# A change to a kernel

A Trainium2 kernel in raw Bass. Each change is traced through the code before it is run; then its result is given, and at the end why.

## The inputs

From the reference program:

~~~python
D_MODEL = 2048
BATCH = 1
SEQ = 256
DEPTH = 1
CTX_LEN = 256
GRID_W = 64
MIX_WIDTH = D_MODEL
MLSTM_HEAD_DIM = 128
MLSTM_HEADS = (MIX_WIDTH // 2) // MLSTM_HEAD_DIM
MLSTM_WIDTH = MLSTM_HEADS * MLSTM_HEAD_DIM
MLSTM_CHUNK = 128
DIFF_V_DIM = 128
DIFF_QK_DIM = DIFF_V_DIM // 2
DIFF_HEADS = (MIX_WIDTH - MLSTM_WIDTH) // DIFF_V_DIM
DIFF_WIDTH = DIFF_HEADS * DIFF_V_DIM
ROPE_FREQS = DIFF_QK_DIM // 4
ROPE_BASE = 10000.0
Q_BLOCK = 128
D_FF = 5632
CONV_W = 3
N_MOD = 6
EPS = 1e-6
OFF_MQ = 0
OFF_MK = MLSTM_WIDTH
OFF_MV = 2 * MLSTM_WIDTH
OFF_MO = 3 * MLSTM_WIDTH
OFF_MG = 4 * MLSTM_WIDTH
OFF_DQ = OFF_MG + 4 * MLSTM_HEADS
OFF_DK = OFF_DQ + DIFF_HEADS * 2 * DIFF_QK_DIM
OFF_DV = OFF_DK + DIFF_HEADS * 2 * DIFF_QK_DIM
IN_COLS = OFF_DV + DIFF_WIDTH
S5_WIDTH = D_MODEL // 4
S5_GROUP = 16
S5_GROUPS = S5_WIDTH // S5_GROUP
S5_STATE = 64
LRU_WIDTH = 3 * D_MODEL // 4
LRU_HEADS = 12
LRU_HEAD_DIM = LRU_WIDTH // LRU_HEADS
CONV_WIDTH = 4
LRU_C = 8.0
MOE_GROUPS = 4
def setup_inputs(seed=0):
    out = dict(first_inputs(seed))
    for name, value in second_inputs(seed + 1).items():
        if name != "x":
            out[name + "_2"] = value
    return out
def setup_inputs(seed=0):
    import zlib
    import numpy as np
    out = dict(_drawn_inputs(seed))
    spreads = {}
    factors = {'conv_qk_b': 19.947,
     'lambda_q1': 200.0,
     'conv_ffn_b': 3.16,
     'norm_mix_w_2': 2.921,
     'b_gate_2': 5.722,
     's5_lam_re_2': 200.0,
     's5_b_re_2': 2.706,
     's5_b_im_2': 2.87,
     's5_c_re_2': 2.853,
     's5_c_im_2': 3.734,
     's5_b_glu_2': 40.933,
     'lru_b_a_2': 26.463,
     'lru_b_x_2': 6.161,
     'b_router_group_2': 39.132,
     'b_router_expert_2': 35.013,
     'norm_final_w_2': 21.508,
     'lambda_q2': 2.678,
     'norm_ffn_w_2': 8.0}
    for name, (base, spread) in spreads.items():
        noise = np.random.default_rng([zlib.crc32(name.encode()), seed]).standard_normal(out[name].shape)
        drawn = base * np.exp(spread * noise) if base else spread * noise
        out[name] = __import__('jax').numpy.asarray(drawn.astype(out[name].dtype))
    for name, factor in factors.items():
        out[name] = (out[name] * factor).astype(out[name].dtype)
    return out
~~~

## The kernel

This version passes the check below. Parts that the changes do not touch are left out, as marked.

~~~python
import math
from contextlib import ExitStack
import numpy as np
import concourse.bass as bass
from concourse import mybir
F32 = mybir.dt.float32
F32R = mybir.dt.float32r
ALU = mybir.AluOpType
ACT = mybir.ActivationFunctionType
AX = mybir.AxisListType
P = 128
D = 2048
KT = D // P
T = 256
TT = T // P
NB = 512
# ... lines 17 to 28 left out
RING = 4
SLOT_K = 4
# ... lines 31 to 38 left out
for _name, _n in COLS:
# ... lines 40 to 42 left out
C_ID, C_REV, C_MF, C_MB, C_ROT, C_PAIR, C_IOTA, C_ROW = 0, 128, 256, 384, 512, 640, 642, 658
# ... lines 44 to 48 left out
N_CONST, N_CONST_ALL = 663, C_PLACE + N_WIN * P
def shape_constants():
# ... lines 51 to 73 left out
    cst[:, C_ROW:C_ROW + N_WIN] = places.reshape(N_WIN, P).T
    cst[:, C_PLACE:C_PLACE + N_WIN * P] = places
# ... lines 76 to 83 stand in the diff
CONV = ("a1", "free", "a2", "d2")
ROWS, ROWS_ADDED = ("free", "d1", "a2", "d2"), ("free", "a1", "d1", "a2", "d2")
GEMMS = [Gemm("mod", MOD_FIRST, 4),
         Gemm("mk", 2, 4, 1, CONV), Gemm("mv", 2, 4), Gemm("dk", 2, 4), Gemm("dv", 2, 4),
# ... lines 88 to 91 left out
for _i, (_f, _n) in enumerate(FFN_PARTS):
# ... lines 93 to 101 left out
GEMMS += [Gemm("moe_up03", 8, 8, 2, MOE), Gemm("moe_down03", 4, 8)]
for _i in (1, 2):
# ... lines 104 to 111 stand in the diff
    if _n < 56:
        _x = 4 + _n // 2
        _at = (SUMMED[_x // 8], _x % 8)
# ... lines 115 to 126 stand in the diff
        SUM_PLACE[_n] = len(RING_ORDER)
        RING_ORDER.append(("sum", _n))
_block, _ring, _stage, RING_AT = 0, [0] * RING, {}, []
# ... lines 130 to 135 stand in the diff
        _stage[_s] = _stage.get(_s, 0) + _g.blocks
    _block += _g.blocks
for _g, _next in zip(GEMMS, GEMMS[1:] + [None]):
    _g.next = _next
KB = 1024
TWO_PI = 6.2831845
APPLY = {"h1": 0, "mix": 8, "ffn": 12, "mix2": 16, "lru": 20, "merged": 24, "moe": 28}
class Steps:
    def __init__(self, eng, sem):
        self.eng, self.sem, self.n, self.dyn = eng, sem, 0, 0
    def __call__(self, ins):
        ins.then_inc(self.sem, 1)
        self.n += 1
        self.eng.wait_ge(self.sem, self.dyn + self.n)
def program(nc, A):
    ctx = ExitStack()
    base = (nc.sbuf_base + 63) // 64 * 64
    def at(name, shape, off, dt=F32):
        return nc.alloc_sbuf_tensor_at(name, shape, dt, offset=base + off)
    sem_of = {}
    def sem(name):
        if name not in sem_of:
            sem_of[name] = ctx.enter_context(nc.semaphore(name))
        return sem_of[name]
    with ctx:
        RAW = at("w_raw", [P, RING, SLOT_K, NB], 0)
        WHI = at("w_hi", [P, 2, SLOT_K, NB], 32 * KB, F32R)
        WLO = at("w_lo", [P, 2, SLOT_K, NB], 48 * KB, F32R)
        A0, B0 = 64 * KB, 128 * KB
# ... lines 165 to 186 left out
        ALO = at("act_lo", [P, KT, T], A0 + 48 * KB, F32R)
        XIN = at("x_in", [P, 2, KT, T], B0)
# ... lines 189 to 195 stand in the diff
        LAMP = at("lambda_products", [P, 2, 64], B0 + 63 * KB + 512)
        MK = at("m_k", [P, HEADS, 2, T], B0)
        MV = at("m_v", [P, 4, HEADS, 129], B0 + 16 * KB)
        DK = at("d_k", [P, HEADS, 2, T], B0 + 16 * KB + 16512)
        DV = at("d_v", [P, 4, HEADS, P], B0 + 32 * KB + 16512)
        KTH = at("k_tanh", [P, 4, 2, T], B0 + 32 * KB + 16512)
# ... lines 202 to 208 stand in the diff
        X = at("x_res", [P, KT, T], B0)
        XF = at("x_features", [P, KT, T], B0 + 16 * KB)
# ... lines 211 to 288 left out
        CST = small("consts", [P, N_CONST])
# ... lines 290 to 303 left out
        PICKG = small("gate_picks", [64, 32])
        C4X = small("c_exact", [P, KT, 4])
# ... lines 306 to 319 left out
        PS = ctx.enter_context(nc.psum_tensor("acc", [P, 8 * NB], F32))
# ... lines 321 to 323 left out
        ring_in = [sem(f"ring_in{r}") for r in range(RING)]
        hi_done = sem("hi_done")
        lo_done = sem("lo_done")
        slot_used = sem("slot_used")
# ... lines 328 to 337 stand in the diff
            return i * n if not isinstance(i, int) or i else 0
        def place_of(g, c):
            return PLACE_OF[(g.name, c)]
        def main_of(g, c):
# ... lines 342 to 349 stand in the diff
            eng.wait_ge(stage_sem[st], mult(i, 2) + (g.base.get(st, 0) + b + 1 + (2 if st == "free" else 0)))
        def all_free(eng, g):
            wait_stage(eng, "free", g, 0, g.blocks - 1)
        def to_hi(act, g, i, c):
            at_ = place_of(g, c)
            r, par = at_ % RING, main_of(g, c) % 2
            act.wait_ge(ring_in[r], mult(i, 16 * g.dmas * (2 * g.slots // RING)) + RING_AT[at_])
# ... lines 357 to 370 stand in the diff
            dve.tensor_tensor(WLO[:, par, h1], RAW[:, r, h1], WHI[:, par, h1].bitcast(F32), ALU.subtract)\
               .then_inc(lo_done, 1)
            if g.name in SUMMED and c % g.slots == g.slots - 1:
                w = 2 * SUMMED.index(g.name) + c // g.slots
                if w:
                    mod_sums_out(dve, w - 1)
# ... lines 377 to 382 left out
        def mod_sums_out(dve, w):
# ... lines 384 to 386 left out
            dve.tensor_tensor(MODC[:, 4 * MOD_FIRST + c0:4 * MOD_FIRST + c0 + n, 0], PS[:, at_:at_ + n],
                              col("b_mod", 4 * MOD_FIRST + c0, n), ALU.add).then_inc(sem("mod_rest"), 1)
        def mod_sum(dve, n):
            mb, q, at_ = n // 4, n % 4, SUM_PLACE[n]
            acc = MACC[:, mb % 2]
            dve.wait_ge(ring_in[at_ % RING], RING_AT[at_])
            if q == 0 and mb >= 2:
                dve.wait_ge(sem("mod_sums_read"), (mb + 1) // 2)
            for k in range(SLOT_K):
                w, s = RAW[:, at_ % RING, k], CS[:, SLOT_K * q + k:SLOT_K * q + k + 1]
# ... lines 397 to 399 left out
                    ins = dve.scalar_tensor_tensor(acc, w, s, acc, ALU.mult, ALU.add)
# ... lines 401 to 407 stand in the diff
            n, s = g.blocks, g.slots
            def work(i, b, prev):
                todo = list(stages)
                for q in range(s):
                    if b > 0 or q >= ahead(g):
                        conv(eng, g, i, b * s + q)
# ... lines 414 to 446 left out
        def narrow(b, half=0):
# ... lines 448 to 483 left out
        def bank(n, m=NB):
            return PS[:, n * NB:n * NB + m]
        sq_done, ss_done, rec_done, rb_done = sem("sq_done"), sem("ss_done"), sem("rec_done"), sem("rb_done")
# ... lines 487 to 489 left out
        def _(sp):
            def src(g):
# ... lines 492 to 523 left out
                if name[:6] == "moe_up":
# ... lines 525 to 538 stand in the diff
                  .then_inc(ring_in[place % RING], 16)
# ... lines 540 to 548 stand in the diff
                        sp.dma_start(RAW[:, r, :, at0:at0 + n],
                                     v[:, bass.ds(row, 1), :, bass.ds(c0, n)]
                                     .rearrange("p q k n -> p (q k) n")).then_inc(ring_in[r], 16)
                    elif not isinstance(row, int):
                        sp.dma_start(RAW[:, r, :, at0:at0 + n], v[:, bass.ds(row, 1), :, c0:c0 + n]
                                     .rearrange("p q k n -> p (q k) n")).then_inc(ring_in[r], 16)
                    else:
                        sp.dma_start(RAW[:, r, :, at0:at0 + n],
                                     v[:, row, :, bass.ds(c0, n)]).then_inc(ring_in[r], 16)
            sp.dma_start(XIN[:, 0], A["xT"].rearrange("p (k t) -> p k t", k=KT)).then_inc(sem("x_in"), 16)
            sp.dma_start(XIN[:, 1], A["ctxT"].rearrange("p (k t) -> p k t", k=KT)).then_inc(sem("x_in"), 16)
# ... lines 560 to 566 left out
            for g in GEMMS[GEMMS.index(G["mo"]):]:
                if g.name == "moe_up03":
                    sp.wait_ge(sem("order"), 1)
# ... lines 570 to 581 left out
            for ch in range(4):
                sp.wait_ge(sem("out_ready"), ch + 1)
                sp.dma_start(A["out"].rearrange("p (k t) -> p k t", k=KT)[:, 4 * ch:4 * ch + 4],
                             OUTB[:, 4 * ch:4 * ch + 4]).then_inc(sem("stored"), 16)
            sp.wait_ge(sem("stored"), 64)
        @block.gpsimd
        def _(pool):
            pool.dma_start(COL[:], A["cols"]).then_inc(sem("cols_in"), 16)
            pool.dma_start(CST[:], A["consts"][:, 0:N_CONST]).then_inc(sem("tables_in"), 16)
# ... lines 591 to 593 left out
            pool.dma_start(WG[:], A["w_gates"].rearrange("p (k n) -> p k n", k=KT)).then_inc(sem("wg_in"), 16)
# ... lines 595 to 644 left out
        def _(act):
            def out_squares(ch, half=0):
# ... lines 647 to 650 left out
                act.activation(SQ[:, ch % 2, n * half:n * half + n], X[:, 4 * ch + n * half:4 * ch + n * half + n], ACT.Square)\
                   .then_inc(sq_done, 1)
# ... lines 653 to 656 left out
            def nothing(*_):
                pass
# ... lines 659 to 685 stand in the diff
                act.wait_ge(sem("x_normed"), ch + 1)
                if ch >= 2:
                    act.wait_ge(hlo_ready, ch - 1)
                for j in range(4):
                    k = 4 * (ch // 2) + j
                    last = act.activation(TMPW[:, s, j], XIN[:, s, k, :], ACT.Identity,
                                          scale=SCALES[:, s, k:k + 1], bias=MODC[:, k, s:s + 1])
                last.then_inc(sem("h1_values"), 1)
            def h1_high(ch):
                k4 = slice(4 * (ch // 2), 4 * (ch // 2) + 4)
                act.wait_ge(sem("h1_values"), ch + 1)
                act.activation(H1HI[:, ch % 2, k4], TMPW[:, ch % 2], ACT.Copy).then_inc(hhi_ready, 1)
            def h1_direct(ch):
                act.wait_ge(sem("h1_scales"), ch // 2 + 1)
                act.wait_ge(sem("x_normed"), ch + 1)
                for k in range(4 * (ch // 2), 4 * (ch // 2) + 4):
# ... lines 702 to 717 stand in the diff
                    act.wait_ge(sem("gate_pe"), 1)
                    act.activation(GALL[:], PS[0:8 * HEADS, 6 * NB:7 * NB], ACT.Copy).then_inc(sem("gate_act"), 1)
# ... lines 720 to 750 left out
                       .then_inc(stage_sem["free"], 1)
# ... lines 752 to 759 left out
            def num_copy(h):
                for d in range(2):
# ... lines 762 to 764 left out
                    act.activation(STAT[:, 0:16].rearrange("p (d u h) -> p d u h", d=2, u=2)[:, d, :, h % 4],
                                   ps[:, :, 128], ACT.Copy).then_inc(sem("m_num"), 1)
            def m_root(half):
                act.wait_ge(sem("t_var"), half + 1)
                act.activation(STAT[:, 16:24], STAT[:, 16:24], ACT.Sqrt).then_inc(sem("t_root"), 1)
# ... lines 770 to 881 left out
                    squares(ps[:, 0], 0, 0).then_inc(stage_sem["free"], 1)
# ... lines 883 to 918 left out
                        last.then_inc(sem("h1_values"), 1)
                        act.wait_ge(sem("h1_values"), 7 + ch + 1)
# ... lines 921 to 980 left out
                                           .then_inc(stage_sem["free"], 1))]
# ... lines 982 to 991 left out
                act.activation(U5[:], narrow(g.b0 + b), ACT.Copy).then_inc(stage_sem["free"], 1)
# ... lines 993 to 1058 left out
                last.then_inc(stage_sem["free"], 1)
# ... lines 1060 to 1069 left out
                    last.then_inc(stage_sem["free"], 1)
                return [s1]
            def split_mixer(c):
                if c < 4:
                    act.wait_ge(sem("s5_out"), 1)
                    k4 = slice(4 * ((c + 1) % 4), 4 * ((c + 1) % 4) + 4)
# ... lines 1076 to 1119 left out
            act.activation(STAT[:, 10:12], STAT[:, 8:10], ACT.Sqrt).then_inc(sem("t_root"), 1)
# ... lines 1121 to 1126 left out
            def packed_hi(ch):
                act.wait_ge(sem("pack_values"), ch + 1)
                act.activation(PK3[:, 8 * ch:8 * ch + 8, 0:PACK], PKT[:, ch], ACT.Copy).then_inc(sem("sorted_hi"), 1)
# ... lines 1130 to 1136 left out
            def tanh_03(g, i, b):
                act.wait_ge(slot_used, mult(i, 2 * g.slots) + (main_of(g, (b + 1) * g.slots - 2) + 1 + 2))
# ... lines 1139 to 1141 left out
                act.activation(S3[:], pack_bank(b), ACT.Copy).then_inc(stage_sem["a2"], 1)
            def act_hi_03(g, i, b):
                wait_stage(act, "mt", g, i, b)
                act.activation(AHI[:, bass.ds(mult(i, 4) + 2 * b, 2)], bank(5).rearrange("p (j t) -> p j t", j=2), ACT.Copy)
                act.activation(TH3[:], bank(7, P), ACT.Tanh, scale=0.5).then_inc(stage_sem["a3"], 1)
            def y_hi_03(g, i, b):
# ... lines 1148 to 1150 left out
                act.activation(YHI[:], pack_bank(b), ACT.Copy).then_inc(sem("y_hi"), 1)
# ... lines 1152 to 1159 left out
            def y_hi(r):
                def s1(g, i, b):
                    wait_block(act, g, i, b)
                    act.wait_ge(sem("y_used"), 4 * r + b)
                    act.activation(YHI[:], halves_of(g.b0 + b, 1)[:, 0], ACT.Copy).then_inc(sem("y_hi"), 1)
# ... lines 1165 to 1176 left out
            for r in (1, 2):
# ... lines 1178 to 1190 left out
                feed(act, to_hi, G[f"moe_down{r}"], [y_hi(r)], beside=beside_down)
# ... lines 1192 to 1194 left out
            act.wait_ge(rec_done, 2)
            act.activation(STAT[:, 8:10], STAT[:, 0:2], ACT.Sqrt).then_inc(rb_done, 1)
            out_scaled(3)
# ... lines 1198 to 1204 stand in the diff
                dve.wait_ge(ss_done, KT)
                rb = RBW[:].rearrange("p s t -> p (s t)")
                st(dve.tensor_scalar(rb, bank(7), 1.0 / D, EPS, ALU.mult, ALU.add))
                dve.reciprocal(rb, rb).then_inc(rec_done, 1)
# ... lines 1209 to 1224 left out
            def last_rows(n, g):
                ps = rows_of(g, 3)
                wait_block(dve, g, 0, 3)
                if n:
# ... lines 1229 to 1232 left out
                    dve.sem_inc(stage_sem["free"], 1)
                    dve.sem_inc(stage_sem["a1"], 1)
# ... lines 1235 to 1242 left out
                dve.sem_inc(stage_sem["d1"], 1)
# ... lines 1244 to 1291 left out
            st(dve.scalar_tensor_tensor(C4F[:, 0:2], C4F[:, 0:2], 1.0, cc, ALU.add, ALU.mult))
            dve.tensor_scalar(C4F[:, 2:4], C4F[:, 0:2], 0.5, None, ALU.mult).then_inc(sem("start_dve"), 1)
            dve.wait_ge(sem("start_dve"), 1)
            st(dve.tensor_copy(CS[:], C4F[:, 2]))
# ... lines 1296 to 1306 stand in the diff
            dve.wait_ge(sem("start_act"), 2)
            st(dve.tensor_tensor(LAM[:, 4:5], LAM[:, 2:3], LAM[:, 3:4], ALU.subtract))
            dve.tensor_scalar(LAM[:, 5:6], LAM[:, 4:5], 0.2, -1.0, ALU.add, ALU.mult)
            for dst, name, n in ((0, "b_gate2", 32), (32, "b_glu", 4), (36, "lru_b_a", 12), (48, "lru_b_x", 12)):
# ... lines 1311 to 1328 stand in the diff
                    last = dve.tensor_tensor(MODC[:, k4], PS[:, at_:at_ + 8].rearrange("p (k v) -> p k v", v=2),
                                             col("b_mod", 16 * half + 4 * n, 4).unsqueeze(2).broadcast_to([P, 4, 2]), ALU.add)
                st(last)
                for v in range(2):
                    last = dve.scalar_tensor_tensor(SCALES[:, v, 4 * n:4 * n + 4], MODC[:, 16 + 4 * n:20 + 4 * n, v], 1.0,
                                                    col("g_pre_mix", 4 * n, 4), ALU.add, ALU.mult)
                last.then_inc(sem("h1_scales"), 1)
            def h1_values(ch):
                s = ch % 2
                dve.wait_ge(sem("h1_scales"), ch // 2 + 1)
                dve.wait_ge(sem("x_normed"), ch + 1)
                for j in range(4):
                    k = 4 * (ch // 2) + j
                    last = dve.tensor_scalar(TMPW[:, s, j], XIN[:, s, k, :], SCALES[:, s, k:k + 1],
                                             MODC[:, k, s:s + 1], ALU.mult, ALU.add)
                st(last)
            def h1_low(ch):
                k4 = slice(4 * (ch // 2), 4 * (ch // 2) + 4)
# ... lines 1347 to 1363 stand in the diff
            def gate_steps(c):
                if c == 4:
                    dve.wait_ge(sem("gate_pe"), 2)
                    dve.wait_ge(sem("tables_in"), 64)
# ... lines 1368 to 1417 left out
                    last.then_inc(stage_sem["free"], 1)
# ... lines 1419 to 1440 left out
            def scales_and_maxima():
# ... lines 1442 to 1449 left out
                dve.tensor_tensor(NEGML[:], NEGM[:], NEGMP[0:HEADS].bitcast(F32), ALU.subtract).then_inc(sem("rounded"), 1)
# ... lines 1451 to 1593 left out
            def mixed_lo(ch):
                k4 = slice(4 * ch, 4 * ch + 4)
# ... lines 1596 to 1619 left out
                       .then_inc(stage_sem["free"], 1)
# ... lines 1621 to 1646 left out
                dve.tensor_tensor(YT[:, b], rows_of(g, b), YT[:, b], ALU.add).then_inc(stage_sem["free"], 1)
# ... lines 1648 to 1729 left out
            def s5_table(step):
                n = step // 3
                if 0 <= n < 2 * S5_TILES:
                    kt, v, tab = n // 2, n % 2, TAB[:, n % 2]
                    k4 = slice(4 * kt, 4 * kt + 4)
# ... lines 1735 to 1772 left out
                last.then_inc(stage_sem["free"], 1)
# ... lines 1774 to 1779 left out
                   .then_inc(stage_sem["free"], 1)
# ... lines 1781 to 1868 left out
            def split_mixer(c):
                if c < 4:
                    k4 = slice(4 * ((c + 1) % 4), 4 * ((c + 1) % 4) + 4)
# ... lines 1872 to 1884 left out
                    last.then_inc(stage_sem["free"], 1)
# ... lines 1886 to 1939 left out
                                             ALU.mult, ALU.add).then_inc(stage_sem["free"], 1)
# ... lines 1941 to 1945 left out
                    dve.sem_inc(stage_sem["free"], 1)
# ... lines 1947 to 2073 left out
                dve.tensor_scalar(DG[:], II[:], SHARE[:, WINDOW[3], e8], None, ALU.mult).then_inc(stage_sem["free"], 1)
# ... lines 2075 to 2084 left out
            def y_lo_03(g, i, b):
                dve.wait_ge(sem("y_hi"), b + 1)
                dve.tensor_tensor(YLO[:], pack_bank(b), YHI[:].bitcast(F32), ALU.subtract).then_inc(sem("y_lo"), 1)
# ... lines 2088 to 2090 left out
                dve.tensor_tensor(x, narrow(g.b0 + b), x, ALU.add).then_inc(stage_sem["free"], 1)
# ... lines 2092 to 2098 left out
                       .then_inc(stage_sem["free"], 1)
# ... lines 2100 to 2109 left out
                       .then_inc(stage_sem["free"], 1)
# ... lines 2111 to 2118 left out
            def add_last(half):
                dve.wait_ge(sem("y_used"), 12 + half)
                x = X[:, 12 + 2 * half:14 + 2 * half]
                dve.tensor_tensor(x, bank(6 + half).rearrange("p (j t) -> p j t", j=2), x, ALU.add).then_inc(sem("x_back"), 1)
# ... lines 2123 to 2165 left out
            dve.reciprocal(STAT[:, 0:2], STAT[:, 0:2]).then_inc(rec_done, 1)
# ... lines 2167 to 2173 left out
        def _(pe):
            pe.sem_inc(slot_used, 2)
            pe.sem_inc(used_first, 2)
            pe.sem_inc(stage_sem["free"], 2)
            ident = CST[:, C_ID:C_ID + P]
            def slot(g, i, b, q, products, within=None):
                c = b * g.slots + q
                par = main_of(g, c) % 2
                wait_slot(pe, hi_first, g, i, c, 0)
                products(par, q, 0, HIGH)
                if within:
                    within()
                wait_slot(pe, lo_first, g, i, c, 0)
# ... lines 2187 to 2198 stand in the diff
                                         start=True, stop=True)
                last.then_inc(sem("mod_sums_read"), 1)
# ... lines 2201 to 2204 left out
            def blocks(g, products, beside=None, ready=None, head=0, first=0):
                def one(i, b):
                    pe.wait_ge(stage_sem["free"], mult(i, 2) + (g.base.get("free", 0) + b + 1))
# ... lines 2208 to 2232 left out
            def weights_still(hi, lo, wide_):
                def products(g, i, b):
                    ps = wide(g.b0 + b) if wide_ else narrow(g.b0 + b)
                    def run(par, q, half, part):
                        for k in range(SLOT_K)[HALVES[half]]:
                            kt = SLOT_K * q + k
                            end = q == g.slots - 1 and k == SLOT_K - 1
                            for j in range(4):
                                out = ps[:, j]
                                first = q == 0 and k == 0 and (wide_ or j % 2 == 0)
                                w = slice(P * j, P * j + P)
                                if part == HIGH:
                                    pe.matmul(out, WHI[:, par, k, w], hi(kt), start=first, stop=False)
                                    last = pe.matmul(out, WHI[:, par, k, w], lo(kt), start=False, stop=False)
                                else:
                                    last = pe.matmul(out, WLO[:, par, k, w], hi(kt), start=False,
                                                     stop=end and (wide_ or j % 2 == 1))
                        return last
                    return run
                return products
            def pairs_move(g, i, b):
                ps = pair(g, b)
                def run(par, q, half, part):
                    for k in range(SLOT_K)[HALVES[half]]:
                        kt = SLOT_K * q + k
                        end = q == g.slots - 1 and k == SLOT_K - 1
                        for j in range(4):
                            w = slice(P * j, P * j + P)
                            if part == HIGH:
                                last = pe.matmul(ps[:, j], WHI[:, par, k, w], HPAIR[:, kt], start=q == 0 and k == 0,
                                                 stop=False)
                            else:
                                last = pe.matmul(ps[:, j, 0], WLO[:, par, k, w], HHI[:, kt], start=False, stop=end)
                    return last
                return run
            def tokens_still(g, i, b):
                ps = wide(g.b0 + b)
                def run(par, q, half, part):
                    for k in range(SLOT_K)[HALVES[half]]:
                        kt = SLOT_K * q + k
                        end = q == g.slots - 1 and k == SLOT_K - 1
                        for j in range(4):
                            x = [h[:, j // 2, kt, P * (j % 2):P * (j % 2) + P] for h in (H1HI, H1LO)]
                            if part == HIGH:
                                pe.matmul(ps[:, j], x[0], WHI[:, par, k], start=q == 0 and k == 0, stop=False)
                                last = pe.matmul(ps[:, j], x[1], WHI[:, par, k], start=False, stop=False)
                            else:
                                last = pe.matmul(ps[:, j], x[0], WLO[:, par, k], start=False, stop=end)
                    return last
                return run
            def by_window(hi, lo, nw):
                def products(g, i, b):
                    ps = rows_of(g, b) if nw == TT else halves_of(g.b0 + b, nw)
                    def run(par, q, half, part):
                        for k in range(SLOT_K)[HALVES[half]]:
                            kt = SLOT_K * q + k
                            end = q == g.slots - 1 and k == SLOT_K - 1
                            for w in range(nw):
                                t = slice(P * w, P * w + P)
                                if part == HIGH:
                                    pe.matmul(ps[:, w], hi[:, kt, t], WHI[:, par, k], start=q == 0 and k == 0, stop=False)
                                    last = pe.matmul(ps[:, w], lo[:, kt, t], WHI[:, par, k], start=False, stop=False)
                                else:
                                    last = pe.matmul(ps[:, w], hi[:, kt, t], WLO[:, par, k], start=False, stop=end)
                        return last
                    return run
                return products
            def out_stats(ch, half=0):
                pe.wait_ge(sq_done, KT // 2 + ch + half + 1)
# ... lines 2302 to 2306 left out
                last.then_inc(ss_done, 1)
            def first_stats(k):
# ... lines 2309 to 2340 stand in the diff
                if c == 2:
# ... lines 2342 to 2353 left out
                    for kind in range(4):
                        pick = PICKG[:, HEADS * kind:HEADS * kind + HEADS]
# ... lines 2356 to 2358 left out
                            last = pe.matmul(PS[0:HEADS, c0:c0 + rhs.shape[1]], pick, rhs, start=True, stop=True)
                    last.then_inc(sem("gate_pe"), 1)
# ... lines 2361 to 2382 stand in the diff
                if c == 1:
                    all_free(pe, G["mk"])
# ... lines 2385 to 2637 left out
            def proj(k):
                def products(g, i, b):
                    ps = proj_bank(k)
                    def run(par, q, half, part):
                        for kk in range(SLOT_K)[HALVES[half]]:
                            kt = SLOT_K * q + kk
                            end = q == g.slots - 1 and kk == SLOT_K - 1
                            for j in range(4):
                                out, w = ps[:, j, 0:T] if q == 0 else ps[:, j, T:2 * T], slice(P * j, P * j + P)
                                if part == HIGH:
                                    pe.matmul(out, WHI[:, par, kk, w], AHI[:, kt], start=q == 0 and kk == 0, stop=False)
                                    last = pe.matmul(out, WHI[:, par, kk, w], ALO[:, kt], start=False, stop=False)
                                else:
                                    last = pe.matmul(out, WLO[:, par, kk, w], AHI[:, kt], start=False, stop=end)
                        return last
# ... lines 2653 to 2731 left out
            def up_03(g, i, b):
                ps, ps3 = halves_of(g.b0 + b, TT), pack_bank(b)
                def run(par, q, half, part):
# ... lines 2735 to 2751 left out
            def down_03(g, i, b):
                ps, ps3 = narrow(g.b0 + b), pack_bank(b)
                def run(par, q, half, part):
# ... lines 2755 to 2813 left out
                pe.wait_ge(stage_sem["free"], mult(i, 2) + (up.base["free"] + b + 1))
# ... lines 2815 to 2832 left out
                pe.wait_ge(stage_sem["free"], down.base["free"] + b + 1)
# ... lines 2834 to 2851 left out
                    pe.wait_ge(stage_sem["free"], mult(i, 2) + (up.base["free"] + b + 1))
# ... lines 2853 to 2869 left out
                    pe.wait_ge(stage_sem["free"], down.base["free"] + b + 1)
# ... lines 2871 to 2956 left out
~~~

## The check

Each version is built for the chip and then run in the instruction-level simulator with its race detector on. The run must end, and the outputs must be finite and agree with the reference within bounds. A version can fail by a data race, a semaphore race, a deadlock, NaN or inf, wrong values, a read of memory that it has not written, or a refusal by the build. The simulator fills memory that was never written with NaN and refuses most reads of bytes that still belong to an earlier tile.

## Change 1, to the kernel above

~~~diff
--- before.py
+++ after.py
@@ -76,8 +76,6 @@
     return cst
 MOD_FIRST = 8
 MOD_REST = 6 * D // NB - MOD_FIRST
-SQ_SLOT = 0
-RAW_FROM = SQ_SLOT + KT + 1
 class Gemm:
     def __init__(self, name, blocks, slots, dmas=1, stages=("free",)):
         self.name, self.blocks, self.slots, self.dmas, self.stages = name, blocks, slots, dmas, stages
@@ -104,8 +102,8 @@
     GEMMS += [Gemm(f"moe_up{_i}", 8, 4, 2, MOE), Gemm(f"moe_down{_i}", 4, 4)]
 G = {g.name: g for g in GEMMS}
 MOD_ORDER = [0, 4, 1, 5, 2, 6, 3, 7]
-FIRST = [("mod", c) for c in range(24)] + [("mk", 0)] + [("mod", c) for c in range(24, 28)] + [("mk", 1)] + \
-        [("mod", c) for c in range(28, 32)] + [("mk", 2), ("mk", 3)]
+FIRST = [("mod", c) for c in range(12)] + [("mk", 0)] + [("mod", c) for c in range(12, 22)] + [("mk", 1)] + \
+        [("mod", c) for c in range(22, 32)] + [("mk", 2), ("mk", 3)]
 SUMMED = ("mk", "mv", "dk", "dv")
 SUMS_AFTER = {}
 for _n in range(4 * MOD_REST):
@@ -115,12 +113,14 @@
     else:
         _at = ("mq" if _n < 60 else "dq", 2 * (_n % 4))
     SUMS_AFTER.setdefault(_at, []).append(_n)
-RING_ORDER, PLACE_OF, MAIN_OF, SUM_PLACE, SUMS_BEFORE = [], {}, {}, {}, {}
+RING_ORDER, PLACE_OF, LOW_AT, MAIN_OF, SUM_PLACE, SUMS_BEFORE = [], {}, [], {}, {}, {}
 _mains = FIRST + [("mk", c) for c in range(4, 8)] + \
          [(_g.name, c) for _g in GEMMS if _g.name not in ("mod", "mk") for c in range(_g.blocks * _g.slots)]
 _before = []
 for _main in _mains:
-    MAIN_OF[_main], PLACE_OF[_main], SUMS_BEFORE[_main] = len(MAIN_OF), len(RING_ORDER), _before
+    PLACE_OF[_main], SUMS_BEFORE[_main] = len(RING_ORDER), _before
+    if _main[0] != "mod":
+        MAIN_OF[_main] = len(MAIN_OF)
     RING_ORDER.append(_main)
     _before = SUMS_AFTER.get(_main, [])
     for _n in _before:
@@ -130,6 +130,8 @@
 for _p, (_name, _c) in enumerate(RING_ORDER):
     _ring[_p % RING] += 16 * (1 if _name == "sum" else G[_name].dmas)
     RING_AT.append(_ring[_p % RING])
+    LOW_AT.append(_p + 1 - 4 * MOD_FIRST if _name != "mod" and _p > PLACE_OF[("mod", 4 * MOD_FIRST - 1)] else
+                  sum(_n != "mod" for _n, _ in RING_ORDER[:_p + 1]))
 for _g in GEMMS:
     _g.b0, _g.base = _block, dict(_stage)
     for _s in _g.stages:
@@ -189,7 +191,6 @@
         SQW = at("squares_wide", [P, KT, 2, T], A0)
         TMPW = at("h_tmp_wide", [P, 2, 4, T], B0 + 48 * KB)
         MROW = at("mod_rows", [4, 2, NB], B0 + 56 * KB)
-        C4 = at("c_pair", [P, KT, 4], B0 + 60 * KB, F32R)
         C4F = at("c_silu", [P, 4, KT], B0 + 60 * KB + 256)
         RBW = at("rstd_wide", [P, 2, T], B0 + 60 * KB + 512)
         LAMV = at("lambdas", [P, 4, 64], B0 + 62 * KB + 512)
@@ -202,7 +203,6 @@
         GALL = at("gates_all", [8 * HEADS, 2 * T], B0 + 16 * KB)
         GROW = at("gates_rows", [HEADS, 4, 2 * T], B0 + 18 * KB)
         GS = at("gates_scan", [HEADS, 3, 2, 2 * T], B0 + 26 * KB)
-        C4W = at("c_pair_wide", [P, KT, P], B0 + 32 * KB, F32R)
         WG = at("w_gates", [P, KT, 32], B0 + 42 * KB)
         WGP = at("w_gates_parts", [P, KT, 64], B0 + 44 * KB, F32R)
         WGH, WGL = WGP[:, :, 0:32], WGP[:, :, 32:64]
@@ -328,10 +328,6 @@
         hi_first, lo_first, used_first = sem("hi_first"), sem("lo_first"), sem("used_first")
         HIGH, LOW = 0, 1
         HALVES = [slice(0, SLOT_K // 2), slice(SLOT_K // 2, SLOT_K)]
-        def split_rows(g, c, half):
-            if half and g.name == "mod" and c >= RAW_FROM:
-                return slice(SLOT_K // 2, SLOT_K - 1)
-            return HALVES[half]
         stage_sem = {s: sem("blk_" + s) for s in ("free", "a1", "c1", "d1", "a2", "d2", "a3", "d3", "mt")}
         dve_st = Steps(None, sem("dve_step"))
         def mult(i, n):
@@ -342,8 +338,8 @@
             return MAIN_OF[(g.name, c)]
         def wait_slot(eng, s, g, i, c, more):
             eng.wait_ge(s, mult(i, 2 * g.slots) + (main_of(g, c) + 1 + more))
-        def wait_place(eng, g, i, c, more):
-            eng.wait_ge(lo_done, mult(i, 2 * g.slots) + (place_of(g, c) + 1 + more))
+        def wait_low(eng, g, i, c):
+            eng.wait_ge(lo_done, mult(i, 2 * g.slots) + LOW_AT[place_of(g, c)])
         def wait_block(eng, g, i, b):
             eng.wait_ge(slot_used, mult(i, 2 * g.slots) + (main_of(g, (b + 1) * g.slots - 1) + 1 + 2))
         def wait_stage(eng, st, g, i, b):
@@ -357,14 +353,13 @@
             wait_slot(act, used_first, g, i, c, 0)
             act.activation(WHI[:, par, HALVES[0]], RAW[:, r, HALVES[0]], ACT.Copy).then_inc(hi_first, 1)
             wait_slot(act, slot_used, g, i, c, 0)
-            rest = split_rows(g, c, 1)
-            act.activation(WHI[:, par, rest], RAW[:, r, rest], ACT.Copy).then_inc(hi_done, 1)
+            act.activation(WHI[:, par, HALVES[1]], RAW[:, r, HALVES[1]], ACT.Copy).then_inc(hi_done, 1)
         def to_lo(dve, g, i, c):
             r, par = place_of(g, c) % RING, main_of(g, c) % 2
             for n in SUMS_BEFORE[(g.name, c)]:
                 mod_sum(dve, n)
             wait_slot(dve, hi_first, g, i, c, 0)
-            h0, h1 = split_rows(g, c, 0), split_rows(g, c, 1)
+            h0, h1 = HALVES
             dve.tensor_tensor(WLO[:, par, h0], RAW[:, r, h0], WHI[:, par, h0].bitcast(F32), ALU.subtract)\
                .then_inc(lo_first, 1)
             wait_slot(dve, hi_done, g, i, c, 0)
@@ -401,7 +396,7 @@
                 if k < SLOT_K - 1:
                     dve_st(ins)
             ins.then_inc(lo_done, 1)
-            dve.wait_ge(lo_done, at_ + 1 + RING)
+            dve.wait_ge(lo_done, LOW_AT[at_])
         def ahead(g):
             return min(2, g.blocks * g.slots)
         def feed(eng, conv, g, stages, steps=None, per=0, beside=None, pre=2, last=None, begin=None, unroll=False, first=0):
@@ -525,14 +520,16 @@
                     return lambda b, q: [(0, 256, A["w_e_gate_2"], ranks[q % n] * 32 + b * 4 + q // n, 0),
                                          (256, 256, A["w_e_up_2"], ranks[q % n] * 32 + b * 4 + q // n, 0)]
                 return lambda b, q: [(0, NB, A["w_e_down_2"], ranks[q % n] * 4 + q // n, b * NB)]
-            def wait_raw(place):
-                name, c = RING_ORDER[place - RING] if place >= RING else ("", 0)
-                if name == "mod" and c >= RAW_FROM:
-                    sp.wait_ge(slot_used, main_of(G["mod"], c) + 1 + 2)
+            def wait_free(place, more=0):
+                if place >= RING:
+                    name, c = RING_ORDER[place - RING]
+                    if name == "mod":
+                        sp.wait_ge(sem("mod_used"), c + 1)
+                    else:
+                        sp.wait_ge(lo_done, more + LOW_AT[place - RING])
             def load_sum(n):
                 place = SUM_PLACE[n]
-                sp.wait_ge(lo_done, place + 1)
-                wait_raw(place)
+                wait_free(place)
                 sp.dma_start(RAW[:, place % RING],
                              A["w_mod"].rearrange("(q k p) n -> p q k n", p=P, k=SLOT_K)
                              [:, n % 4, :, (MOD_FIRST + n // 4) * NB:(MOD_FIRST + n // 4 + 1) * NB])\
@@ -540,9 +537,7 @@
             def load(g, i, b, q, f):
                 c = b * g.slots + q
                 r = place_of(g, c) % RING
-                wait_place(sp, g, i, c, 0)
-                if isinstance(i, int):
-                    wait_raw(place_of(g, c))
+                wait_free(place_of(g, c), mult(i, 2 * g.slots))
                 for at0, n, w, row, c0 in f(mult(i, 2) + b, q):
                     v = w.rearrange("(q k p) n -> p q k n", p=P, k=SLOT_K)
                     if not isinstance(row, int) and not isinstance(c0, int):
@@ -659,27 +654,12 @@
             act.wait_ge(sem("cols_in"), 16)
             act.activation(C4F[:, 0:2], col("c", 0, 32).rearrange("p (v k) -> p v k", v=2), ACT.Tanh, scale=0.5)\
                .then_inc(sem("start_act"), 1)
-            act.wait_ge(sem("start_dve"), 1)
-            act.activation(C4[:].rearrange("p k (v h) -> p v k h", v=2)[:, :, :, 0], C4F[:, 2:4], ACT.Copy)\
-               .then_inc(sem("c_ready"), 1)
             act.wait_ge(sem("start_dve"), 2)
             act.activation(LAM[:, 2:4], LAM[:, 0:2], ACT.Exp).then_inc(sem("start_act"), 1)
             def mod_rows(b):
-                wait_block(act, G["mod"], 0, b)
+                act.wait_ge(sem("mod_used"), 4 * b + 4)
                 act.activation(MROW[:, b % 2], PS[0:4, (4 + b % 2) * NB:(5 + b % 2) * NB], ACT.Copy)\
                    .then_inc(stage_sem["free"], 1)
-            def first_norm(m):
-                if SQ_SLOT <= m < SQ_SLOT + KT // 2:
-                    k = 2 * (m - SQ_SLOT)
-                    if k == 0:
-                        act.wait_ge(sem("x_in"), 32)
-                    act.activation(SQW[:, k:k + 2].rearrange("p k s t -> p s k t"), XIN[:, :, k:k + 2, :], ACT.Square)\
-                       .then_inc(sq_done, 1)
-                if m == SQ_SLOT + KT + 2:
-                    act.wait_ge(rec_done, 1)
-                    act.activation(RBW[:], RBW[:], ACT.Sqrt).then_inc(rb_done, 1)
-                    act.wait_ge(sem("wg_in"), 16)
-                    act.activation(WGH, WG[:], ACT.Copy).then_inc(sem("start_act"), 1)
             def h1_values(ch):
                 s = ch % 2
                 act.wait_ge(sem("h1_scales"), ch // 2 + 1)
@@ -702,16 +682,27 @@
                     last = act.activation(H1HI[:, ch % 2, k], XIN[:, ch % 2, k, :], ACT.Identity,
                                           scale=SCALES[:, ch % 2, k:k + 1], bias=MODC[:, k, ch % 2:ch % 2 + 1])
                 last.then_inc(hhi_ready, 1)
-            for m, (name, c) in enumerate(FIRST):
-                to_hi(act, G[name], 0, c)
-                first_norm(m)
-                for b in range(8):
-                    if m == main_of(G["mod"], 4 * b + 3) + 2:
-                        mod_rows(b)
-                for ch in {21: (0,), 22: (1,), 24: (2,), 25: (3,), 29: (4,), 30: (5,), 35: (6,)}.get(m, ()):
-                    h1_values(ch)
-                for ch in {23: (0, 1), 25: (2, 3), 30: (4, 5), 35: (6,)}.get(m, ()):
-                    h1_high(ch)
+            act.wait_ge(sem("x_in"), 32)
+            for k in range(0, KT, 2):
+                act.activation(SQW[:, k:k + 2].rearrange("p k s t -> p s k t"), XIN[:, :, k:k + 2, :], ACT.Square)\
+                   .then_inc(sq_done, 1)
+            act.wait_ge(rec_done, 1)
+            act.activation(RBW[:], RBW[:], ACT.Sqrt).then_inc(rb_done, 1)
+            act.wait_ge(sem("wg_in"), 16)
+            act.activation(WGH, WG[:], ACT.Copy).then_inc(sem("start_act"), 1)
+            for q in range(4):
+                mod_rows(2 * q)
+                mod_rows(2 * q + 1)
+                if q:
+                    to_hi(act, G["mk"], 0, q - 1)
+                if q == 3:
+                    to_hi(act, G["mk"], 0, q)
+                h1_values(2 * q)
+                if q < 3:
+                    h1_values(2 * q + 1)
+                h1_high(2 * q)
+                if q < 3:
+                    h1_high(2 * q + 1)
             h1_direct(7)
             def gate_steps(c):
                 if c == 4:
@@ -1198,7 +1189,6 @@
         @block.vector
         def _(dve):
             st, dve_st.eng = dve_st, dve
-            dve.sem_inc(lo_done, RING)
             def nothing(*_):
                 pass
             def var():
@@ -1296,11 +1286,6 @@
             st(dve.memset(C4X[:], 0.0))
             dve.tensor_copy(C4X[:].rearrange("p k (v h) -> p v k h", v=2)[:, :, :, 0], C4F[:, 2:4])\
                .then_inc(sem("c_ready"), 1)
-            dve.wait_ge(sem("c_ready"), 2)
-            c4 = C4[:].rearrange("p k (v h) -> p v k h", v=2)
-            st(dve.tensor_tensor(c4[:, :, :, 1], C4F[:, 2:4], c4[:, :, :, 0].bitcast(F32), ALU.subtract))
-            dve.tensor_copy(C4W[:].rearrange("p k (r v) -> p k r v", v=4),
-                            C4[:].bitcast(F32).unsqueeze(2).broadcast_to([P, KT, P // 4, 4])).then_inc(sem("c_ready"), 1)
             dve.wait_ge(sem("tables_in"), 64)
             st(dve.tensor_tensor(LAMP[:], LAMV[:, 0:4:2], LAMV[:, 1:4:2], ALU.mult))
             dve.reduce_sum(LAM[:, 0:2], LAMP[:], axis=AX.X).then_inc(sem("start_dve"), 1)
@@ -1311,18 +1296,12 @@
                 dve.tensor_scalar(HALF[:, dst:dst + n], col(name, 0, n), 0.5, None, ALU.mult)
             dve.scalar_tensor_tensor(HALF[:, 60:72], col("lru_lambda", 0, 12), -1.0, col("lru_lambda", 0, 12), ALU.mult, ALU.max)\
                .then_inc(sem("start_dve"), 1)
-            def first_norm(m):
-                if m == SQ_SLOT + KT + 1:
-                    var()
-                n = m - (SQ_SLOT + KT + 3)
-                if n == 0:
-                    dve.wait_ge(rb_done, 1)
-                if 0 <= n < 8:
-                    s, k4 = n % 2, slice(4 * (n // 2), 4 * (n // 2) + 4)
-                    dve.tensor_tensor(XIN[:, s, k4], XIN[:, s, k4], RBW[:, s].unsqueeze(1).broadcast_to([P, 4, T]),
-                                      ALU.mult).then_inc(sem("x_normed"), 1)
+            def x_norm(n):
+                s, k4 = n % 2, slice(4 * (n // 2), 4 * (n // 2) + 4)
+                dve.tensor_tensor(XIN[:, s, k4], XIN[:, s, k4], RBW[:, s].unsqueeze(1).broadcast_to([P, 4, T]),
+                                  ALU.mult).then_inc(sem("x_normed"), 1)
             def h1_scales(n):
-                dve.wait_ge(sem("mod_cols"), max(2 * n + 2, 4))
+                dve.wait_ge(sem("mod_cols"), 2 * n + 2)
                 for half in range(2):
                     k4 = slice(16 * half + 4 * n, 16 * half + 4 * n + 4)
                     at_ = 6 * NB + 16 * n + 8 * half
@@ -1347,17 +1326,22 @@
                 dve.wait_ge(hhi_ready, ch + 1)
                 dve.tensor_tensor(H1LO[:, ch % 2, k4], TMPW[:, ch % 2], H1HI[:, ch % 2, k4].bitcast(F32), ALU.subtract)\
                    .then_inc(hlo_ready, 1)
-            for m, (name, c) in enumerate(FIRST):
-                to_lo(dve, G[name], 0, c)
-                first_norm(m)
-                for n in {19: (0, 1), 27: (2,), 35: (3,)}.get(m, ()):
-                    h1_scales(n)
-                for ch in {23: (0, 1), 25: (2, 3), 30: (4, 5)}.get(m, ()):
-                    h1_low(ch)
-                if m == 28:
-                    dve.wait_ge(sem("start_act"), 3)
-                    dve.tensor_tensor(PICKG[:], CST[0:64, C_ID:C_ID + 32], CST[0:64, C_ID + 32:C_ID + 64], ALU.add)
-                    dve.tensor_tensor(WGL, WG[:], WGH.bitcast(F32), ALU.subtract).then_inc(sem("start_dve"), 1)
+            var()
+            dve.wait_ge(rb_done, 1)
+            for n in range(8):
+                x_norm(n)
+            dve.wait_ge(sem("start_act"), 3)
+            dve.tensor_tensor(PICKG[:], CST[0:64, C_ID:C_ID + 32], CST[0:64, C_ID + 32:C_ID + 64], ALU.add)
+            dve.tensor_tensor(WGL, WG[:], WGH.bitcast(F32), ALU.subtract).then_inc(sem("start_dve"), 1)
+            for q in range(4):
+                h1_scales(q)
+                if q:
+                    to_lo(dve, G["mk"], 0, q - 1)
+                if q < 3:
+                    h1_low(2 * q)
+                    h1_low(2 * q + 1)
+                else:
+                    to_lo(dve, G["mk"], 0, q)
             h1_values(7)
             h1_low(6)
             h1_low(7)
@@ -2187,12 +2171,12 @@
                 products(par, q, 0, LOW).then_inc(used_first, 1)
                 wait_slot(pe, hi_done, g, i, c, 0)
                 products(par, q, 1, HIGH)
-                wait_place(pe, g, i, c, RING)
+                wait_low(pe, g, i, c)
                 products(par, q, 1, LOW).then_inc(slot_used, 1)
             def mod_sums(w, free):
                 pe.wait_ge(stage_sem["free"], free)
                 for mb in sums_of(w):
-                    pe.wait_ge(lo_done, SUM_PLACE[4 * mb + 3] + 1 + RING)
+                    pe.wait_ge(lo_done, LOW_AT[SUM_PLACE[4 * mb + 3]])
                     for j in range(4):
                         at_ = sums_at(w, mb) + j
                         last = pe.matmul(PS[:, at_:at_ + 1], MACC[:, mb % 2, P * j:P * j + P], ONES[:, 0:1],
@@ -2309,32 +2293,23 @@
                 pe.wait_ge(sq_done, k // 2 + 1)
                 pe.matmul(bank(7).rearrange("p (s t) -> p s t", s=2), ONES[:], SQW[:, k],
                           start=k == 0, stop=k == KT - 1).then_inc(ss_done, 1)
-            def mod(g, i, b):
-                par_b = b % 2
-                def run(par, q, half, part):
-                    out, every = PS[0:4, (4 + par_b) * NB:(5 + par_b) * NB], bank(4 + par_b)
-                    c = b * g.slots + q
-                    if c >= RAW_FROM and half and part == HIGH:
-                        pe.matmul(out, C4X[:, SLOT_K * q + SLOT_K - 1], RAW[:, place_of(g, c) % RING, SLOT_K - 1], start=False, stop=False)
-                    for k in range(SLOT_K)[split_rows(g, c, half)]:
-                        kt = SLOT_K * q + k
-                        if part == HIGH:
-                            last = pe.matmul(every, C4W[:, kt], WHI[:, par, k], start=q == 0 and k == 0, stop=False)
-                        else:
-                            last = pe.matmul(every, C4W[:, kt], WLO[:, par, k], start=False,
-                                             stop=q == g.slots - 1 and half == 1 and k == split_rows(g, c, 1).stop - 1)
-                    return last
-                return run
+            def mod_slot(c):
+                b, q, place = c // 4, c % 4, PLACE_OF[("mod", c)]
+                pe.wait_ge(ring_in[place % RING], RING_AT[place])
+                for k in range(SLOT_K):
+                    last = pe.matmul(PS[0:4, (4 + b % 2) * NB:(5 + b % 2) * NB], C4X[:, SLOT_K * q + k], RAW[:, place % RING, k],
+                                     start=q == 0 and k == 0, stop=q == 3 and k == SLOT_K - 1)
+                last.then_inc(sem("mod_used"), 1)
             def mod_cols(b):
                 wait_stage(pe, "free", G["mod"], 0, b)
-                if b in (4, 6):
+                if b % 2 == 0 and b:
                     pe.wait_ge(sem("h1_scales"), b // 2)
                 for j in range(4):
                     at_ = 6 * NB + 8 * b + 2 * j
                     last = pe.matmul(PS[:, at_:at_ + 2], MROW[:, b % 2, P * j:P * j + P],
                                      CST[0:4, C_PAIR:C_PAIR + 2], start=True, stop=True)
                 last.then_inc(sem("mod_cols"), 1)
-            pe.wait_ge(sem("c_ready"), 3)
+            pe.wait_ge(sem("c_ready"), 1)
             pe.wait_ge(sem("tables_in"), 64)
             pe.wait_ge(sem("ones"), 1)
             def gate_rows(c):
@@ -2361,22 +2336,20 @@
                 if c == 3:
                     pe.wait_ge(sem("gate_dve"), 1)
             wide_h1 = weights_still(lambda k: H1HI[:, :, k], lambda k: H1LO[:, :, k], True)
-            for m, (name, c) in enumerate(FIRST):
+            for k in range(KT):
+                first_stats(k)
+            for name, c in FIRST:
                 if name == "mod":
-                    b, q = c // 4, c % 4
-                    if q == 0:
-                        pe.wait_ge(stage_sem["free"], b + 1)
-                    slot(G["mod"], 0, b, q, mod(G["mod"], 0, b))
-                    if SQ_SLOT < c <= SQ_SLOT + KT:
-                        first_stats(c - SQ_SLOT - 1)
+                    if c % 4 == 0:
+                        pe.wait_ge(stage_sem["free"], c // 4 + 1)
+                    mod_slot(c)
+                    if c % 4 == 1 and c > 4:
+                        mod_cols(c // 4 - 1)
                 else:
                     if c == 3:
                         gate_rows(2)
                     pe.wait_ge(hlo_ready, 2 * c + 2)
                     slot(G["mk"], 0, 0, c, wide_h1(G["mk"], 0, 0), within=(lambda: mod_cols(7)) if c == 2 else None)
-                for b in range(7):
-                    if m == (main_of(G["mod"], 4 * b + 3) + 2 if b != 4 else 23):
-                        mod_cols(b)
             gate_rows(3)
             blocks(G["mk"], wide_h1, first=1)
             def gate_cols(c):
~~~

### Trace

1. The diff, hunk by hunk.
 - `SQ_SLOT`, `RAW_FROM` go.
 - `FIRST` becomes mod 0..11, mk0, mod 12..21, mk1, mod 22..31, mk2, mk3.
 - `MAIN_OF` skips mod; new `LOW_AT` gives the `lo_done` value per place.
 - Buffers `C4` and `C4W` go; `split_rows` goes.
 - `wait_place` becomes `wait_low`; `to_hi`/`to_lo` use plain `HALVES`; `mod_sum` waits `LOW_AT[at_]`.
 - SP: `wait_free` on `mod_used` or `lo_done`.
 - ACT: the C4 copy goes; `mod_rows` waits `mod_used`; squares, sqrt and WGH run up front; then a loop over `q` in 0..3.
 - DVE: the initial `lo_done` of 4 goes, as do the C4/C4W writes; `x_norm` runs up front; then a loop over `q`.
 - PE: `mod_slot` multiplies raw fp32 `RAW` by `C4X` into bank 4 or 5; `c_ready` is awaited at 1; all stats come first; `mod_cols(b)` is placed at `c % 4 == 1`.

2. Do the ring tables agree with the increments? Places: mod 0..11 at 0..11, mk0 at 12, mod 12..21 at 13..22, mk1 at 23, mod 22..31 at 24..33, mk2 at 34, mk3 at 35, mk4 at 36. The first sums hang after ("mk", 4), at 37 and 38. `LOW_AT` is 1 at place 12, 2 at 23, 34+1-32 = 3 at 34, 4 at 35, 5 at 36, 6 at 37. The non-mod users of `lo_done` number exactly so, and the start value is now 0. The counts match.

3. Does parity or a slot count move? `MAIN_OF` of mk0 falls from 24 to 0 and of mk4 from 36 to 4. `pe.sem_inc(slot_used, 2)` still gives the two-deep lead: mk2 waits `slot_used` >= 3, meaning mk0 used. `par` alternates 0,1,0,1. This closes.

4. Is a `RAW` slot overwritten early? Place 4 waits `mod_used` >= 1 (mod0), place 16 waits `lo_done` >= 1 (mk0), place 37 waits `mod_used` >= 32 (place 33 is mod31). `mod_used` is raised by the last of the four matmuls reading the slot, and the Trainium skill's TensorE page states that matmuls complete in program order. For mk, `lo_done` comes after the wait on `hi_done`, so ACT's reads are covered too. Closed.

5. Are the operands of `mod_slot` legal and written? `C4X` receives a memset and then the copy of `C4F[:, 2:4]` into columns 0 and 2, ending with `.then_inc(sem("c_ready"), 1)`; PE waits 1. Columns 1 and 3 are zero, so the `C_PAIR` sum keeps its value. The output is 4 x 512 fp32, one bank, and the group starts with `start=q == 0 and k == 0` and ends at q == 3, k == 3. Both operands are fp32 in SBUF. Sound.

6. The start chain. ACT issues eight squares after `x_in` >= 32; PE's 16 `first_stats` each wait `sq_done` k//2+1 and raise `ss_done` to 16; DVE's `var()` awaits it and raises `rec_done`; ACT takes the root and raises `rb_done`; DVE then runs eight `x_norm`. Later writes over the `SQW` area follow `x_normed`, hence `ss_done`. `start_act` reaches 1, 2, 3, and ACT's wait `start_dve` >= 2 is met by `reduce_sum`, which needs no ACT step beyond the Tanh. No cycle arises here.

7. First trip of the main loop. PE runs mod 0..3 with `free` from its start value 2. ACT at q=0 runs `mod_rows(0)` on `mod_used` >= 4 and `mod_rows(1)` on `mod_used` >= 8. PE block 1 needs `free` >= 2; block 2 needs `free` >= 3, met by `mod_rows(0)`. After mod5 PE runs `mod_cols(0)` (`free` >= 3), after mod9 `mod_cols(1)` (`free` >= 4). DVE's `h1_scales(0)` needs `mod_cols` >= 2, then ACT runs `h1_values(0)`, `h1_values(1)`, `h1_high(0)`, `h1_high(1)`, and DVE `h1_low(0)`, `h1_low(1)`, giving `hlo_ready` = 2. PE finishes mod11 with `mod_used` = 12.

8. Does mk0 get its high half? PE's next entry in `FIRST` is ("mk", 0). It passes `pe.wait_ge(hlo_ready, 2 * c + 2)` with 2 and enters `slot(G["mk"], 0, 0, 0, ...)`, whose first line is `wait_slot(pe, hi_first, g, i, c, 0)`: `hi_first` >= 0+1. The only increment toward that is in `to_hi`, `act.activation(WHI[:, par, HALVES[0]], ...).then_inc(hi_first, 1)`. The printed start increments on PE cover `slot_used`, `used_first` and `free`, not `hi_first`.

9. Where does ACT call it? In the q=1 trip: `mod_rows(2 * q)`, `mod_rows(2 * q + 1)`, then `if q: to_hi(act, G["mk"], 0, q - 1)`. `mod_rows(2)` waits `mod_used` >= 12, met. `mod_rows(3)` waits `act.wait_ge(sem("mod_used"), 4 * b + 4)` = 16.

10. Can `mod_used` reach 16? Each `mod_slot` adds 1, and PE has issued mod 0..11 only. Mod 12..15 stand after mk0 in `FIRST`, on the same PE stream. PE stands at `hi_first` >= 1, ACT at `mod_used` >= 16, and ACT's `to_hi` is behind that wait. DVE at q=1 waits in `h1_scales(1)` for `mod_cols` >= 4, and `mod_cols(2)` is issued only after mod13. SP has filled places up to 15 and stands at place 16, needing `lo_done` >= 1. No engine outside this circle raises `hi_first` or `mod_used`.

11. Would a different timing escape? The waits are cumulative and the order on each engine is fixed, so no. The second placement has the same shape: mk1 stands after mod21, while ACT's q=2 trip awaits `mod_rows(5)`, `mod_used` >= 24, before `to_hi` of mk1. The third is consistent as to ACT's waits, since mk2 follows all 32 mod slots.

12. Weighing. The ring counts, buffers and the raw fp32 product hold up. The cycle between PE's wait on `hi_first` >= 1 and ACT's wait on `mod_used` >= 16 is certain on every schedule and comes before any output is stored. The forecast is a hang at mk0.

Verdict before the run: it deadlocks (chance of passing: 2 in 100).

### Result

The version deadlocked.

~~~text
DeadlockException: Deadlock detected!
simulate(): machine quiescent with 53 timeline(s) still parked — deadlock:
  core 0 I-11117: parked on SemWait { wait: SyncWait { sync_type: semaphore, id: 107, ant_name: Some("hi_first"), wait_mode: sem_ge_imm, wait_value: Some(1), wait_reg: None }, receive_overhead_ns: 29 }
  core 0 I-11135
~~~

## Trying a fix

Steps 8 to 11 found it: `hi_first`, `wait_value: Some(1)`, is PE's wait at mk0; the cut message shows little more. Repair in `FIRST`: `to_lo` also stands behind `h1_scales(1)`, so mk0 must follow mod17 (`mod_cols(3)`), and mk1, the same slip, mod25 (`mod_cols(5)`).

~~~diff
--- before.py
+++ after.py
@@ -103,6 +103,6 @@
 G = {g.name: g for g in GEMMS}
 MOD_ORDER = [0, 4, 1, 5, 2, 6, 3, 7]
-FIRST = [("mod", c) for c in range(12)] + [("mk", 0)] + [("mod", c) for c in range(12, 22)] + [("mk", 1)] + \
-        [("mod", c) for c in range(22, 32)] + [("mk", 2), ("mk", 3)]
+FIRST = [("mod", c) for c in range(18)] + [("mk", 0)] + [("mod", c) for c in range(18, 26)] + [("mk", 1)] + \
+        [("mod", c) for c in range(26, 32)] + [("mk", 2), ("mk", 3)]
 SUMMED = ("mk", "mv", "dk", "dv")
 SUMS_AFTER = {}
~~~

At mk0 `mod_used` is 18 and `mod_cols` 4, so ACT passes `mod_rows(3)` and DVE passes `h1_scales(1)`. At mk1 the counts are 26 and 6, against needs of 24 and 6. mk2 calls `mod_cols(7)` between its high and low products, ahead of its wait on `lo_first`. Places become 18 and 27, and the ring tables follow. The left-out load order of SP and a hidden race remain the risks; a pass is likely. Chance of passing: 83 in 100.

The patched version passed the check.

The run confirms that mk0 and mk1 no longer stop PE, and that the ring tables hold with the new order; the patched version was not run on a chip. The patch cures the fault. It gives up part of the intended interleaving: mk0 comes six mod slots later, mk1 four. The code shows another place to mend, the order of `to_hi` and `to_lo` in ACT's and DVE's loops. Moving mk0 or mk1 alone was not tested.

## Why change 1 failed

The deciding rule comes from the code: cumulative waits in a fixed order on each engine. A slot on PE may stand in `FIRST` only after every mod slot that ACT and DVE await, directly or through `mod_cols`, before they convert that slot.

Before the change PE, ACT and DVE each walked the same `FIRST`, one slot per entry. mk0 stood after mod 0..23 and mk1 after mod 0..27, with `mod_rows(b)` hung two entries behind its last slot. The change gave ACT and DVE loops of their own over `q`, and moved mk0 and mk1 forward without matching those loops.

The Trainium skill's page on debugging hangs lists unsatisfiable waits as a cause of hangs, so a chip would hang too (not run).

The trace in hindsight. Steps 8 to 10 decided it. Step 10 also saw DVE held in `h1_scales(1)`, which is a second circle: curing ACT's order alone would have left PE waiting for `lo_first`. Step 11's mk1 case recounts: 22 mod slots issued against 24 awaited. Step 8 cites only the printed start increments, with some lines left out; the message bears it out. The patched version keeps the ring tables' formulas, `wait_free` and `mod_slot` of steps 2 to 5, with mk0 and mk1 now at places 18 and 27, and those closures stand under the check.

To carry over. When a change interleaves two kinds of slots on PE, take each wait of PE for a conversion, and compare the counts that PE has issued before that wait with every wait that ACT or DVE places before that conversion. Work inside the slot but ahead of the wait counts, as `mod_cols(7)` does in mk2.
